# A change to a kernel

A Trainium2 kernel in raw Bass. Each change is traced through the code before it is run; then its result is given, and at the end why.

## The inputs

From the reference program:

~~~python
D_MODEL = 1024
BATCH = 1
SEQ = 512
DEPTH = 1
SSM_WIDTH = D_MODEL // 2
SSM_GROUP = 16
SSM_GROUPS = SSM_WIDTH // SSM_GROUP
SSM_STATE = 64
DT_MIN = 1e-3
DT_MAX = 1e-1
N_HEADS = 8
HEAD_DIM = 64
ATTN_WIDTH = N_HEADS * HEAD_DIM
IDX_HEADS = 8
IDX_DIM = 64
TOPK_KEYS = 256
Q_BLOCK = 128
N_EXPERTS = 32
TOP_K = 4
D_FF = D_MODEL
SWIGLU_LIMIT = 7.0
SWIGLU_ALPHA = 1.702
MOE_BLOCK = 128
N_BRANCHES = 2
LN_EPS = 1e-5
DEEPNORM_ALPHA = (2 * DEPTH) ** 0.25
DEEPNORM_BETA = (8 * DEPTH) ** -0.25
IN_SIZES = (SSM_WIDTH, ATTN_WIDTH, ATTN_WIDTH, ATTN_WIDTH, IDX_HEADS * IDX_DIM, IDX_DIM, IDX_HEADS, N_BRANCHES * D_MODEL)
IN_WIDTH = SSM_WIDTH + 3 * ATTN_WIDTH + IDX_HEADS * IDX_DIM + IDX_DIM + IDX_HEADS + N_BRANCHES * D_MODEL
kernel_name = "hybrid_s5_dsa_moe_deepnorm"
_drawn_inputs = setup_inputs
def setup_inputs(seed: int = 0) -> dict:
    key = jax.random.key(seed)
    ks = jax.random.split(key, 26)
    f32 = jnp.float32
    def nrm(k, shape, scale):
        return scale * jax.random.normal(k, shape, f32)
    nl, d = DEPTH, D_MODEL
    n_idx = jnp.arange(SSM_STATE, dtype=f32)
    g_shape = (nl, SSM_GROUPS, SSM_STATE)
    return {
        "x": nrm(ks[0], (BATCH, SEQ, d), 1.0),
        "ln_in_g": 1.0 + nrm(ks[1], (d,), 0.02),
        "ln_in_b": nrm(ks[2], (d,), 0.02),
        "w_in": nrm(ks[3], (nl, d, IN_WIDTH), d ** -0.5),
        "b_gate": nrm(ks[4], (nl, N_BRANCHES * d), 0.02),
        "lam_re": -0.5 + nrm(ks[5], g_shape, 0.01),
        "lam_im": math.pi * n_idx + nrm(ks[6], g_shape, 0.01),
        "log_dt": jax.random.uniform(ks[7], (nl, SSM_GROUPS), f32, math.log(DT_MIN), math.log(DT_MAX)),
        "b_re": nrm(ks[8], (nl, SSM_GROUPS, SSM_STATE, SSM_GROUP), (2 * SSM_GROUP) ** -0.5),
        "b_im": nrm(ks[9], (nl, SSM_GROUPS, SSM_STATE, SSM_GROUP), (2 * SSM_GROUP) ** -0.5),
        "c_re": nrm(ks[10], (nl, SSM_GROUPS, SSM_GROUP, SSM_STATE), 0.5),
        "c_im": nrm(ks[11], (nl, SSM_GROUPS, SSM_GROUP, SSM_STATE), 0.5),
        "d_skip": nrm(ks[12], (nl, SSM_GROUPS, SSM_GROUP), 1.0),
        "w_glu": nrm(ks[13], (nl, SSM_WIDTH, 2 * d), SSM_WIDTH ** -0.5),
        "w_attn_proj": nrm(ks[14], (nl, ATTN_WIDTH, d), ATTN_WIDTH ** -0.5),
        "w_o": nrm(ks[15], (nl, d, d), DEEPNORM_BETA * d ** -0.5),
        "ln1_g": 1.0 + nrm(ks[16], (nl, d), 0.02),
        "ln1_b": nrm(ks[17], (nl, d), 0.02),
        "w_router": nrm(ks[18], (nl, d, N_EXPERTS), d ** -0.5),
        "b_router": nrm(ks[19], (nl, N_EXPERTS), 0.01),
        "w_up": nrm(ks[20], (nl, N_EXPERTS, d, 2 * D_FF), d ** -0.5),
        "b_up": nrm(ks[21], (nl, N_EXPERTS, 2 * D_FF), 0.02),
        "w_down": nrm(ks[22], (nl, N_EXPERTS, D_FF, d), DEEPNORM_BETA * D_FF ** -0.5),
        "b_down": nrm(ks[23], (nl, N_EXPERTS, d), 0.02),
        "ln2_g": 1.0 + nrm(ks[24], (nl, d), 0.02),
        "ln2_b": nrm(ks[25], (nl, d), 0.02),
    }
def setup_inputs(seed=0):
    import zlib
    import numpy as np
    out = dict(_drawn_inputs(seed))
    spreads = {}
    factors = {'b_gate': 24.376,
     'lam_re': 64.0,
     'b_router': 3.365,
     'b_up': 8.0,
     'b_down': 6.424,
     'ln2_g': 8.141,
     'ln2_b': 8.007,
     'b_re': 3.373,
     'b_im': 2.874,
     'c_re': 3.028,
     'c_im': 3.312}
    for name, (base, spread) in spreads.items():
        noise = np.random.default_rng([zlib.crc32(name.encode()), seed]).standard_normal(out[name].shape)
        drawn = base * np.exp(spread * noise) if base else spread * noise
        out[name] = jnp.asarray(drawn.astype(out[name].dtype))
    for name, factor in factors.items():
        out[name] = (out[name] * factor).astype(out[name].dtype)
    return out
~~~

## The kernel

This version passes the check below. Parts that the changes do not touch are left out, as marked.

~~~python
from contextlib import ExitStack
import concourse.bass as bass
from concourse import mybir
ACT = mybir.ActivationFunctionType
ALU = mybir.AluOpType
AXL = mybir.AxisListType
F32 = mybir.dt.float32
F32R = mybir.dt.float32r
BF16 = mybir.dt.bfloat16
I32 = mybir.dt.int32
U32 = mybir.dt.uint32
P = 128
SEQ = 512
DM = 1024
TT = SEQ // P
# ... lines 16 to 23 left out
NE = 32
TOPK = 4
DFF = 1024
BLK = 96
# ... lines 28 to 49 left out
MASKED = -3.0e38
# ... lines 51 to 59 left out
        self.engine, self.sem, self.n, self.base = engine, sem, 0, None
# ... lines 61 to 64 left out
def build(nc, a, out):
# ... lines 66 to 76 left out
    with ExitStack() as ctx:
        def sb(name, shape, dt=F32):
            return ctx.enter_context(nc.sbuf_tensor(name, shape, dt))
        def sem(name):
            return ctx.enter_context(nc.semaphore(name))
# ... lines 82 to 97 left out
        qiT = sb("qiT", [P, 4, SEQ])
# ... lines 99 to 104 left out
        gb = sb("gb", [P, 2, DM])
# ... lines 106 to 112 left out
        mvx = sb("mvx", [P, TT, 2])
        rsx = sb("rsx", [P, TT, 2])
        eps = sb("eps", [P, 1])
        half_pi = sb("half_pi", [P, 1])
        stats = sb("stats", [P, 2, 6])
        mv = sb("mv", [P, 2])
        rstd = sb("rstd", [P, 2])
# ... lines 120 to 123 left out
        at_scr = -(-nc.sbuf_base // 32) * 32
        scr = sb("scr", [P, 16, SEQ])
# ... lines 126 to 141 left out
        gates = sb("gates", [P, TT, TOPK])
# ... lines 143 to 146 left out
        before = sb("before", [P, P], BF16)
# ... lines 148 to 152 left out
        addr = sb("addr", [P, TT, TOPK])
        addr_i = sb("addr_i", [P, TT * TOPK], I32)
        more_i = sb("more_i", [P, MORE_TILES * TOPK], I32)
        code = sb("code", [P, TT * TOPK], I32)
# ... lines 157 to 160 left out
        row_now = sb("row_now", [BLK, 1], I32)
        tok_out = sb("tok_out", [BLK, 1], I32)
        gate_now = sb("gate_now", [BLK, 1])
# ... lines 164 to 179 stand in the diff
        hT_hi = over("hT_hi", [P, KD, SEQ], F32R, at_scr, 4 * 4 * SEQ)
# ... lines 181 to 186 stand in the diff
        mix_lo, mix_hi = (over(f"mix_{q}", [P, KD, SEQ], F32R, at_ring, 4 * (4 + r) * CHUNK)
                          for r, q in enumerate(("lo", "hi")))
        wo_raw = [ring[:, c, :].rearrange("p (k n) -> p k n", k=KD) for c in (0, 3)]
# ... lines 190 to 192 left out
        split_at = [(at_ring, 4 * PART * (NRAW + 2 * r)) for r in range(NSPLIT - 1)] + [(at_scr, 0)]
        w_hi = [over(f"w_hi{r}", [P, PART], F32R, *where) for r, where in enumerate(split_at)]
        w_lo = [over(f"w_lo{r}", [P, PART], F32R, where[0], where[1] + 4 * PART) for r, where in enumerate(split_at)]
        x_hi, x_lo = (over(f"x_{q}", [P, KD, BLK], F32R, at_u, 4096 * r) for r, q in enumerate(("hi", "lo")))
        a_hi, a_lo = (over(f"a_{q}", [P, KD, BLK], F32R, at_v, 4096 * r) for r, q in enumerate(("hi", "lo")))
        act_s = far[0:BLK, 0:2, :]
        sig = [qiT[0:BLK, r, :] for r in range(2)]
        swl = [qiT[0:BLK, 2 + r, :] for r in range(2)]
        ysb = far[0:BLK, 2:4, :]
        ps = [ctx.enter_context(nc.psum_tensor(f"ps{i}", [P, 512], F32)) for i in range(8)]
# ... lines 203 to 218 left out
        s_one = sem("row_space_cleared")
        s_d, s_a, s_g = sem("vector_steps"), sem("scalar_steps"), sem("pool_steps")
        s_xhat, s_rstd, s_var = sem("xhat_ready"), sem("std_ready"), sem("var_ready")
# ... lines 222 to 240 left out
        s_h1, s_h1T, s_h1e, s_lgt, s_lgfree = (sem("h1_ready"), sem("h1_transposed"), sem("h1T_ready"),
                                               sem("router_done"), sem("router_taken"))
        s_v8, s_ge = sem("top_ready"), sem("gate_exp_ready")
        s_h1row = sem("h1_rows_written")
        s_chosen, s_cnt, s_adr = sem("chosen_ready"), sem("counts_done"), sem("addresses_ready")
# ... lines 246 to 254 stand in the diff
        s_hi, s_lo = sem("upper_parts_ready"), sem("part_split")
        s_sig, s_act = sem("sigmoid_ready"), sem("act_ready")
# ... lines 257 to 274 left out
            tiles += [("at", i, "v")]
# ... lines 276 to 308 left out
        def _(sp):
# ... lines 310 to 339 left out
            for n in range(1, NFRONT):
                chunk(n)
                if n == 1:
                    for r, nm in enumerate(("ln_in_g", "ln_in_b")):
                        sp.dma_start(gb[:, r, :], a[nm].partition_broadcast(P)).then_inc(s_gb1, 16)
# ... lines 345 to 351 stand in the diff
                src = a["w_up"][0, bass.ds(e, 1), P * p:P * p + P, :].rearrange("o p n -> p (o n)")
                sp.dma_start(raw_of(c), src).then_inc(s_raw[(AHEAD + c) % NRAW], 16)
            def down(t, c, e, p):
                src = a["w_down"][0, bass.ds(e, 1), 2 * P * p:2 * P * p + 2 * P, :].rearrange("o (p k) n -> p (o k n)", k=2)
# ... lines 356 to 361 left out
            sp.wait_ge(s_scat, 16 * TT * TOPK)
# ... lines 363 to 369 left out
            with sp.Fori(0, final) as i:
                now = sp.value_load(etab_i[0:1, bass.ds(i, 1)], min_val=0, max_val=NE - 1)
                later = sp.value_load(etab_i[0:1, bass.ds(i + 1, 1)], min_val=0, max_val=NE - 1)
# ... lines 373 to 378 left out
            now = sp.value_load(etab_i[0:1, bass.ds(final, 1)], min_val=0, max_val=NE - 1)
# ... lines 380 to 392 left out
        def _(pool):
# ... lines 394 to 396 left out
            g.affine_select(out=ident[:, :], in_=ident[:, :], compare_op=ALU.not_equal, fill=1.0, base=0,
                            pattern=[[-1, P]], channel_multiplier=1).then_inc(s_const, 1)
            step(g.iota(tcol_i[:, :], pattern=[[1, SEQ]], base=0, channel_multiplier=0))
            g.tensor_copy(tcol[:, :], tcol_i[:, :]).then_inc(s_const, 1)
            pool.wait_ge(s_const, 2)
            for j in range(SJ):
# ... lines 403 to 406 left out
                lo = turn[:, 1, :]
                step(g.tensor_scalar(r, tcol[:, :], tau, ROUND, ALU.mult, ALU.add))
                step(g.tensor_scalar(r, r, ROUND, None, ALU.subtract))
                pool.wait_ge(s_prod, 2 * j + 2)
                step(g.tensor_tensor(f, f, r, ALU.subtract))
                step(g.tensor_tensor(f, f, lo, ALU.add))
# ... lines 413 to 415 left out
            step(g.affine_select(out=before[:, :], in_=before[:, :], compare_op=ALU.is_gt, fill=0.0, base=0,
                                 pattern=[[1, P]], channel_multiplier=-1))
            step(g.memset(empty[:, :], NOROW))
# ... lines 419 to 427 stand in the diff
            for t in range(TT):
                step(g.tensor_tensor(h[:, t, :], h[:, t, :], gb[:, 0, :], ALU.mult))
                g.tensor_tensor(h[:, t, :], h[:, t, :], gb[:, 1, :], ALU.add).then_inc(s_hrow, 1)
                pool.wait_ge(s_hrow, t + 1)
            pool.wait_ge(s_far0, 1)
            g.affine_select(out=far[:, 0, :], in_=far[:, 0, :], compare_op=ALU.is_ge, fill=FAR, base=0,
                            pattern=[[-1, SEQ]], channel_multiplier=1).then_inc(s_masked, 1)
            def gate_lo(g_tile):
                pool.wait_ge(s_whi, g_tile + 1)
                w = wg_lo[:, (5 + g_tile // 4) % 2, :, P * (g_tile % 4):P * (g_tile % 4) + P]
                g.tensor_tensor(w, gate_weights(g_tile), wg_hi[:, g_tile % 2], ALU.subtract).then_inc(s_wlo, 1)
            pool.wait_ge(s_wi, 1)
            pool.wait_ge(s_hThi, 1)
            g.tensor_tensor(hT_lo[:, 4:8, :], hT[:, 4:8, :], hT_hi[:, 4:8, :], ALU.subtract).then_inc(s_hTlo_g, 1)
# ... lines 442 to 447 left out
            for i in range((TT - 1) * HEADS):
                if i % HEADS == HEADS - 1:
                    t = i // HEADS + 1
                    pool.wait_ge(s_relufree, HEADS * t)
                    g.affine_select(out=score[:, t % 2, P * t:P * t + P], in_=score[:, t % 2, P * t:P * t + P],
                                    compare_op=ALU.is_ge, fill=MASKED, base=0, pattern=[[-1, P]],
# ... lines 454 to 462 left out
            for m in range(16):
# ... lines 464 to 470 left out
                g.tensor_tensor(glu_part(wg_lo[:, slot].rearrange("p (k r) n -> p k r n", r=2), m), w,
                                wglu_hi[:, m % 8], ALU.subtract).then_inc(s_glulo, 1)
                pool.wait_ge(s_glulo, m + 1)
            for n in range(2 * KD):
                r, k = n // KD, n % KD
                pool.wait_ge(s_wohi, n + 1)
# ... lines 477 to 486 stand in the diff
            def write_first(t):
                pool.wait_ge(s_adr, t + 1)
                for k in range(TOPK):
                    c = TOPK * t + k
                    g.indirect_dma_start(first_list, bass.IndirectOffsetOnAxis(ap=addr_i[:, c:c + 1], axis=0),
                                         code[:, c:c + 1], None, bounds_check=BLK * NE - 1,
# ... lines 493 to 502 stand in the diff
            final = pool.value_load(etab_i[0:1, NB:NB + 1], min_val=NE - 1, max_val=NB - 2)
            pool.wait_ge(s_h1row, 16 * TT)
            zero, last_tok, last_row = (pool.alloc_register(x) for x in ("nothing", "last_token", "last_gate"))
            pool.reg_mov(zero, 0)
            def gather(i):
                pool.wait_ge(s_tnow, i + 1)
                pool.reg_add(last_tok, zero, SEQ - 1)
                g.indirect_dma_start(xg[:, :], None, h1_rows,
                                     bass.IndirectOffsetOnAxis(ap=tok_now[:, 0:1], axis=0),
                                     bounds_check=last_tok, oob_is_err=False).then_inc(s_gat, 16)
            def gates_in(i):
                pool.wait_ge(s_rnow, i + 1)
                pool.reg_add(last_row, zero, SEQ * TOPK - 1)
                g.indirect_dma_start(gate_now[:, :], None, gate_rows,
                                     bass.IndirectOffsetOnAxis(ap=row_now[:, 0:1], axis=0),
                                     bounds_check=last_row, oob_is_err=False).then_inc(s_ggat, 16)
            def rows_out(i):
                pool.wait_ge(s_ysb, i * 2 + 3)
                pool.reg_add(last_tok, zero, SEQ - 1)
                g.indirect_dma_start(sum_rows, bass.IndirectOffsetOnAxis(ap=tok_out[:, 0:1], axis=0),
                                     ysb.rearrange("p a b -> p (a b)"), None, bounds_check=last_tok,
                                     oob_is_err=False, compute_op=ALU.add).then_inc(s_yout, 16)
# ... lines 525 to 528 left out
            for c in range(MORE_TILES * TOPK):
                if c % TOPK == 0:
                    pool.wait_ge(s_adr_m, c // TOPK + 1)
                g.indirect_dma_start(more_list, bass.IndirectOffsetOnAxis(ap=more_i[:, c:c + 1], axis=0),
                                     code[:, FIRST + c:FIRST + c + 1], None, bounds_check=BLK * BTAIL - 1,
                                     oob_is_err=False).then_inc(s_scat_m, 16)
            pool.wait_ge(s_scat_m, 16 * MORE_TILES * TOPK)
# ... lines 536 to 548 left out
        def _(act):
            s = nc.scalar
            step = Steps(act, s_a)
            for row, src in ((0, a["lam_re"][0].rearrange("(j w) n -> j (w n)", w=2)),
# ... lines 553 to 557 left out
                act.dma_start(ptin[row:row + src.shape[0], :], src).then_inc(s_ptl, 16)
            act.dma_start(ldt[2 * SJ:3 * SJ, :], a["log_dt"][0].rearrange("(j w) -> j w", w=2)).then_inc(s_ptl, 16)
            act.wait_ge(s_ptT, 1)
            s.activation(ptab[:, :], ps[2][:, 0:NPAR], ACT.Copy).then_inc(s_ptab, 1)
            for t in range(TT):
                act.wait_ge(s_var, t + 1)
                s.activation(rsx[:, t, 0:1], mvx[:, t, 1:2], ACT.Sqrt, bias=eps[:, 0:1]).then_inc(s_rstd, 1)
# ... lines 565 to 568 left out
            for k in range(KD):
                act.wait_ge(s_lnT, k + 1)
                s.activation(hT[:, k, :], ps[4 + k % 4][:, :], ACT.Identity, scale=gbc[:, 0, k:k + 1],
                             bias=gbc[:, 1, k:k + 1]).then_inc(s_hT, 1)
# ... lines 573 to 575 left out
            s.activation(spw[:, 7, :], spw[:, 6, :], ACT.Sin, scale=-1.0, bias=half_pi[:, 0:1]).then_inc(s_sc, 1)
            def phase_products(j):
# ... lines 578 to 581 left out
                s.activation(phase[:, j % 2, :], tcol[:, :], ACT.Copy, scale=spw[:, 21, j:j + 1]).then_inc(s_prod, 1)
                s.activation(turn[:, 1, :], tcol[:, :], ACT.Copy, scale=spw[:, 22, j:j + 1]).then_inc(s_prod, 1)
            def trigs(j):
# ... lines 585 to 591 left out
                s.activation(trig[:, j % 2, 0, :], trig[:, j % 2, 0, :], ACT.Sin, scale=-TWO_PI,
                             bias=half_pi[:, 0:1]).then_inc(s_phfree, 1)
# ... lines 594 to 625 left out
            for q in range(8):
                act.wait_ge(s_bbT, q + 1)
                r, qq = q // 4, q % 4
                s.activation(bT[:, r, qq, :], ps[4 + q % 4][:, 0:P], ACT.Copy).then_inc(s_bT, 1)
# ... lines 630 to 636 left out
            def gate_hi(g):
                c = 5 + g // 4
                act.wait_ge(s_w[c % 2], 16 * (c // 2 + 1))
                s.activation(wg_hi[:, g % 2], gate_weights(g), ACT.Copy).then_inc(s_whi, 1)
            act.wait_ge(s_far0, 1)
            s.activation(hT_hi[:, :, :], hT, ACT.Copy).then_inc(s_hThi, 1)
# ... lines 643 to 655 left out
            while tiles[n][0] == "g":
                take(n)
                n += 1
                if g_done == 13:
                    act.wait_ge(s_far, TT - 1)
                    act.wait_ge(s_gelu, 4)
                    s.activation(u_hi[:, :, :], uT[:, :, :], ACT.Copy).then_inc(s_uhi, 1)
# ... lines 663 to 665 left out
            def exps(i):
# ... lines 667 to 670 left out
                s.activation(prob[:, i % 2, 0:NQT[t]], logit[:, i % 2, 0:NQT[t]], ACT.Exp, scale=HD ** -0.5,
                             bias=amax[:, i % 2:i % 2 + 1], accum_out=rsum[:, t, hh:hh + 1]).then_inc(s_pr, 1)
            def keep_pT(i):
# ... lines 674 to 677 left out
                s.activation(pT[:, i % 2, 0:NQT[t]], ps[7][:, 0:NQT[t]], ACT.Copy).then_inc(s_pT, 1)
            for i in range(len(STEPS) + 2):
# ... lines 680 to 683 left out
                if i % 4 == 3 and n < first_tile["at"]:
                    take(n)
                    n += 2
                if i >= 2 and STEPS[i - 2][1] == HEADS - 1:
                    t = STEPS[i - 2][0]
                    act.wait_ge(s_oTp, t + 1)
                    s.activation(qiT[:, :, P * t:P * t + P], ps[3][:, :].rearrange("p (k q) -> p k q", k=4),
                                 ACT.Copy).then_inc(s_oT, 1)
            while n < first_tile["at"]:
# ... lines 693 to 695 left out
            for r, nm in enumerate(("ln1_g", "ln1_b")):
                act.dma_start(gb[:, r, :], a[nm][0].partition_broadcast(P)).then_inc(s_gb2, 16)
            wait_chunk(act, 12)
            for i in range(KD):
                if i == KD // 2:
                    act.wait_ge(s_w1o, 16)
                for n in (2 * i, 2 * i + 1):
                    s.activation(wo_hi[n // KD][:, n % KD, :], wo_raw[n // KD][:, n % KD, :], ACT.Copy)\
                        .then_inc(s_wohi, 1)
                act.wait_ge(s_mix, i + 1)
                s.activation(mix_hi[:, i, :], mixT[:, i, :], ACT.Copy).then_inc(s_mixhi, 1)
            def hi(t, c):
                act.wait_ge(s_raw[(AHEAD + c) % NRAW], (t * 2 + (AHEAD + c) // NRAW) * 16 + 16)
# ... lines 709 to 731 stand in the diff
                act.dma_start(h1_rows.rearrange("(t p) d -> p t d", p=P)[:, t, :], h[:, t, :]).then_inc(s_h1row, 16)
                for r in range(2):
                    act.wait_ge(s_h1T, 2 * t + r + 1)
                    if t > 0:
                        act.wait_ge(s_lgt, t)
                    s.activation(hT1[:, 4 * r:4 * r + 4, :], ps[6 + r][:, :].rearrange("p (k q) -> p k q", k=4),
                                 ACT.Copy).then_inc(s_h1e, 1)
                act.wait_ge(s_v8, t + 1)
                s.activation(all_exp[:, t, :], lg[:, :], ACT.Exp, bias=gneg[:, 0:1])
                s.activation(gates[:, t, :], rt8[:, t, 0:TOPK], ACT.Exp, bias=gneg[:, 0:1],
                             accum_out=gsum[:, 0:1]).then_inc(s_ge, 1)
            for r, nm in enumerate(("ln2_g", "ln2_b")):
                act.dma_start(gb[:, r, :], a[nm][0].partition_broadcast(P)).then_inc(s_gb3, 16)
            act.wait_ge(s_gts, TT)
            act.dma_start(gate_rows.rearrange("(t p k) o -> p t (k o)", t=TT, k=TOPK), gates[:, :, :]).then_inc(s_grow, 16)
            act.wait_ge(s_gdT, 1)
            s.activation(gdT, ps[3][0:NE, :], ACT.Copy).then_inc(s_gdTe, 1)
            act.wait_ge(s_tab, 1)
            final = act.value_load(etab_i[0:1, NB:NB + 1], min_val=NE - 1, max_val=NB - 2)
            def T_hi(dst, half, job, bank):
                act.wait_ge(s_tr, job + 1)
                s.activation(dst[:, 4 * half:4 * half + 4, :].rearrange("p k t -> p (k t)"), ps[bank][:, 0:4 * BLK],
                             ACT.Copy).then_inc(s_thi, 1)
            def sigm(t, c):
                act.wait_ge(s_cu, part_no(t, c) + 1)
                for half in range(2):
                    s.activation(sig[half], ps[half][0:BLK, :], ACT.Sigmoid, scale=SWI).then_inc(s_sig, 1)
# ... lines 759 to 764 stand in the diff
            hi(-1, 15)
            for half in range(2):
                T_hi(x_hi, half, 2 + half, 6 + half)
# ... lines 768 to 782 left out
            def y_back(t, c):
                act.wait_ge(s_ggat, t * 16 + 16)
                act.wait_ge(s_cu, part_no(t, c) + 1)
                for r in range(2):
                    s.activation(ysb[:, r, :], ps[4 + r][0:BLK, :], ACT.Copy, scale=gate_now[:, 0:1]).then_inc(s_ysb, 1)
# ... lines 788 to 792 left out
            for t in range(TT):
                act.wait_ge(s_var, 2 * TT + t + 1)
                s.activation(rsx[:, t, 0:1], mvx[:, t, 1:2], ACT.Sqrt, bias=eps[:, 0:1]).then_inc(s_rstd, 1)
        @block.vector
        def _(dve):
            d = nc.vector
# ... lines 799 to 812 stand in the diff
                    step(d.bn_stats(stats[:, r, :], h[:, t, 512 * r:512 * r + 512]))
                d.bn_aggr(mvx[:, t, :], stats[:, :, :]).then_inc(s_var, 1)
                dve.wait_ge(s_var, t + 1)
            def shift(t):
                dve.wait_ge(s_rstd, t + 1)
                step(d.reciprocal(rsx[:, t, 1:2], rsx[:, t, 0:1]))
                d.tensor_scalar(h[:, t, :], h[:, t, :], mvx[:, t, 0:1], rsx[:, t, 1:2], ALU.subtract, ALU.mult)\
                    .then_inc(s_xhat, 1)
            dve.wait_ge(s_ptl, 7 * 16)
            d.tensor_copy(ptin[2 * SJ:3 * SJ, :].rearrange("j (w n) -> j w n", w=2),
                          ldt[2 * SJ:3 * SJ, :].unsqueeze(2).to_broadcast([SJ, 2, STATES])).then_inc(s_ptx, 1)
# ... lines 824 to 833 left out
            step(d.tensor_scalar(W(8), W(3), 1.0 / TWO_PI, ROUND, ALU.mult, ALU.add))
            step(d.tensor_scalar(W(8), W(8), ROUND, None, ALU.subtract))
            for c in (PI_C1, PI_C2, PI_C3):
                step(d.scalar_tensor_tensor(W(3), W(8), -c, W(3), ALU.mult, ALU.add))
            d.tensor_scalar(W(4), W(3), PI_SAFE, -PI_SAFE, ALU.min, ALU.max).then_inc(s_th, 1)
            step(d.tensor_scalar(W(20), W(3), 1.0 / TWO_PI, None, ALU.mult))
            step(d.tensor_scalar(W(21), W(20), ROUND14, None, ALU.add))
            step(d.tensor_scalar(W(21), W(21), ROUND14, None, ALU.subtract))
            d.tensor_tensor(W(22), W(20), W(21), ALU.subtract).then_inc(s_tau, 1)
            dve.wait_ge(s_sc, 2)
            step(d.tensor_tensor(W(9), W(2), W(7), ALU.mult))
            step(d.tensor_scalar(W(9), W(9), 1.0, None, ALU.subtract))
# ... lines 846 to 848 left out
            step(d.tensor_tensor(W(11), W(11), W(12), ALU.add))
            step(d.reciprocal(W(11), W(11)))
            for dst, (p0, q0), (p1, q1), op in ((14, (9, lr), (10, li), ALU.add), (15, (10, lr), (9, li), ALU.subtract)):
# ... lines 852 to 856 left out
            cr, ci = (spw[:, q, :].unsqueeze(2).to_broadcast([P, SJ, GROUP]) for q in (14, 15))
# ... lines 858 to 860 left out
            for r, (x0, x1, op) in enumerate(((cr, ci, ALU.subtract), (ci, cr, ALU.add))):
                step(d.tensor_tensor(tmp[:, 0], x0, braw[:, 0], ALU.mult))
                step(d.tensor_tensor(tmp[:, 1], x1, braw[:, 1], ALU.mult))
                for w in range(2):
                    rows = slice(64 * w, 64 * w + 64)
# ... lines 866 to 883 left out
            def s5(j):
# ... lines 885 to 907 left out
                d.tensor_tensor(w_im, m[:, 0, :], m[:, 2, :], ALU.add).then_inc(s_st, 1)
                dve.wait_ge(s_st, j + 1)
            def y_out(q):
                dve.wait_ge(s_stfree, 4 * q + 4)
                d.scalar_tensor_tensor(uT[:, q, :], uT[:, q, :], dskip[:, q:q + 1], ps[5 - q % 2][:, :],
                                       ALU.mult, ALU.add).then_inc(s_yfree, 1)
# ... lines 914 to 923 left out
            d.tensor_scalar(far[:, 0, :], tcol[:, :], -1.0, qpos[:, 0:1], ALU.mult, ALU.add).then_inc(s_far0, 1)
            dve.wait_ge(s_wi, 1)
            dve.wait_ge(s_hThi, 1)
            d.tensor_tensor(hT_lo[:, 0:4, :], hT[:, 0:4, :], hT_hi[:, 0:4, :], ALU.subtract).then_inc(s_hTlo, 1)
            step(d.tensor_scalar(wi[:, :, :], wi_ps(ps), HEADS ** -0.5, None, ALU.mult))
            for t in range(1, TT):
# ... lines 930 to 946 left out
                d.scalar_tensor_tensor(far[:, t, 0:nk], far[:, t, 0:nk], qpos[:, t:t + 1], tcol[:, 0:nk],
                                       ALU.add, ALU.subtract).then_inc(s_far, 1)
# ... lines 949 to 951 left out
            d.tensor_tensor(u_lo[:, :, :], uT[:, :, :], u_hi[:, :, :], ALU.subtract).then_inc(s_ulo, 1)
            def logits(i):
# ... lines 954 to 959 left out
                step(d.scalar_tensor_tensor(lgt, far[:, t, 0:nk], -SLOPES[hh] * HD ** 0.5, ps[5 + i % 2][:, 0:nk],
                                            ALU.mult, ALU.add))
# ... lines 962 to 971 left out
            for i in range(len(STEPS) + 2):
# ... lines 973 to 976 left out
                if i >= 2 and STEPS[i - 2][1] == HEADS - 1:
# ... lines 978 to 980 left out
                    step(d.reciprocal(rinv[:, :], rsum[:, t, :]))
                    if t > 0:
                        dve.wait_ge(s_oTp, t)
                    d.tensor_tensor(oq.rearrange("p o (h e) -> p (o h) e", h=HEADS),
                                    ps[2][:, :].rearrange("p (h e) -> p h e", h=HEADS),
                                    rinv[:, :].unsqueeze(2).to_broadcast([P, HEADS, HD]), ALU.mult).then_inc(s_on, 1)
                    dve.wait_ge(s_on, t + 1)
            def mix_lower(i):
                dve.wait_ge(s_mixhi, i + 1)
                d.tensor_tensor(mix_lo[:, i, :], mixT[:, i, :], mix_hi[:, i, :], ALU.subtract).then_inc(s_mixlo, 1)
            for i in range(8):
                n = first_tile["at"] + i
# ... lines 993 to 995 left out
                d.tensor_tensor(mixT[:, i, :], gate[:, i, :], mix_t[:, 0, :], ALU.add).then_inc(s_mix, 1)
# ... lines 997 to 1000 left out
            def first_addresses(t):
# ... lines 1002 to 1004 left out
                step(d.scalar_tensor_tensor(ad, pos[:, t, :], float(NE), tcol[:, 0:NE], ALU.mult, ALU.add))
                for k in range(TOPK):
                    step(d.scalar_tensor_tensor(picked, tcol[:, 0:NE], rif[:, t, k:k + 1], ad, ALU.is_equal, ALU.mult,
                                                accum_out=addr[:, t, k:k + 1]))
                d.tensor_copy(addr_i[:, TOPK * t:TOPK * t + TOPK], addr[:, t, :]).then_inc(s_adr, 1)
                dve.wait_ge(s_adr, t + 1)
            def lo(t, c):
                dve.wait_ge(s_hi, part_no(t, c) + 1)
                d.tensor_tensor(lo_of(c)[:, :], raw_of(c), hi_of(c)[:, :], ALU.subtract).then_inc(s_lo, 1)
            dve.wait_ge(s_hrow, TT)
            dve.wait_ge(s_gb2, 32)
            for t in range(TT):
                for r in range(2):
                    n = 2 * t + r
                    dve.wait_ge(s_wo, n + 1)
# ... lines 1020 to 1033 stand in the diff
                step(d.max(rt8[:, t, :], lg[:, :]))
                step(d.max_index(ri8[:, t, :], rt8[:, t, :], lg[:, :]))
                d.tensor_scalar(gneg[:, :], rt8[:, t, 0:1], -1.0, None, ALU.mult).then_inc(s_v8, 1)
                step(d.tensor_copy(rif[:, t, :], ri8[:, t, :]))
                step(d.tensor_scalar(chosen[:, t, :], tcol[:, 0:NE], rif[:, t, 0:1], None, ALU.is_equal))
                for k in range(1, TOPK):
                    step(d.scalar_tensor_tensor(chosen[:, t, :], tcol[:, 0:NE], rif[:, t, k:k + 1], chosen[:, t, :],
                                                ALU.is_equal, ALU.add))
                d.tensor_copy(chosen_b[:, t, :], chosen[:, t, :]).then_inc(s_chosen, 1)
                dve.wait_ge(s_ge, t + 1)
                step(d.reciprocal(gsum[:, 1:2], gsum[:, 0:1]))
# ... lines 1045 to 1053 left out
            for b in MORE[1:]:
                step(d.scalar_tensor_tensor(more, cnt, float(BLK * b), more, ALU.is_gt, ALU.add))
            step(d.memset(t0, 1.0))
            step(d.tensor_tensor_scan(upto_e, t0, more, 0.0, ALU.mult, ALU.add))
            step(d.tensor_copy(etab[0:1, 0:NE], tcol[0:1, 0:NE]))
            step(d.tensor_tensor(xcmp[:, :, :], upto_e[0:1, :].unsqueeze(1).to_broadcast([1, BTAIL, NE]),
                                 tcol[0:1, 0:BTAIL].unsqueeze(2).to_broadcast([1, BTAIL, NE]), ALU.is_le))
            step(d.reduce_sum(etab[0:1, NE:NB], xcmp[:, :, :], AXL.X))
            step(d.tensor_scalar(etab[0:1, NE:NB], etab[0:1, NE:NB], float(NE - 1), None, ALU.min))
            step(d.tensor_scalar(etab[0:1, NB:NB + 1], upto_e[0:1, NE - 1:NE], float(NE - 1), None, ALU.add))
            d.tensor_copy(etab_i[:, :], etab[:, :]).then_inc(s_tab, 1)
            dve.wait_ge(s_tab, 1)
            step(d.tensor_tensor(t0, upto_e, more, ALU.subtract))
            step(d.tensor_scalar(t0, t0, 1.0, None, ALU.subtract))
            def more_addresses(t):
                ad, f = adw[:, t, 0, :], fw[:, t, :]
                step(d.tensor_scalar(f, pos[:, t, :], float(BLK), None, ALU.is_ge))
                for b in [b for b in MORE[1:] if b * BLK < (t + 1) * P]:
                    step(d.scalar_tensor_tensor(f, pos[:, t, :], float(BLK * b), f, ALU.is_ge, ALU.add))
                step(d.tensor_tensor(ad, t0, f, ALU.add))
                step(d.scalar_tensor_tensor(pos[:, t, :], f, -float(BLK), pos[:, t, :], ALU.mult, ALU.add))
                step(d.scalar_tensor_tensor(ad, pos[:, t, :], float(BTAIL), ad, ALU.mult, ALU.add))
                step(d.tensor_scalar(f, f, 0.5, float(2 * BLK * NB), ALU.is_lt, ALU.mult))
                step(d.tensor_tensor(ad, ad, f, ALU.add))
                for k in range(TOPK):
                    step(d.scalar_tensor_tensor(adw[:, t, 1, :], tcol[:, 0:NE], rif[:, t, k:k + 1], ad, ALU.is_equal,
                                                ALU.mult, accum_out=addr[:, t, k:k + 1]))
                m0 = TOPK * t - FIRST
                d.tensor_copy(more_i[:, m0:m0 + TOPK], addr[:, t, :]).then_inc(s_adr_m, 1)
            for t in range(TT - MORE_TILES, 2):
# ... lines 1084 to 1090 stand in the diff
            for t in range(TT):
                for r in range(2):
                    dve.wait_ge(s_gb, 2 * t + r + 1)
                    d.scalar_tensor_tensor(h[:, t, 512 * r:512 * r + 512], h[:, t, 512 * r:512 * r + 512], ALPHA,
                                           ps[4 + r][:, :], ALU.mult, ALU.add).then_inc(s_gbf, 1)
            lo(-1, 6)
            final = dve.value_load(etab_i[0:1, NB:NB + 1], min_val=NE - 1, max_val=NB - 2)
            def T_lo(dst, upper, half, job, bank):
                dve.wait_ge(s_thi, job + 1)
                four = lambda x: x[:, 4 * half:4 * half + 4, :].rearrange("p k t -> p (k t)")
                d.tensor_tensor(four(dst), ps[bank][:, 0:4 * BLK], four(upper), ALU.subtract).then_inc(s_tlo, 1)
# ... lines 1102 to 1116 left out
            def next_token(i):
                dve.wait_ge(s_gat, i * 16)
                step(d.tensor_copy(slot_now[:, :], slots[:, bass.ds(i, 1)]))
                d.tensor_scalar(tok_now[:, :], slot_now[:, :], 2, None, ALU.arith_shift_right).then_inc(s_tnow, 1)
            def next_row(i):
                dve.wait_ge(s_yout, i * 16 + 16)
                step(d.tensor_copy(row_now[:, :], slots[:, bass.ds(i, 1)]))
# ... lines 1124 to 1129 left out
            lo(-1, 7)
            more_addresses(3)
            for c in range(8, 15):
                lo(-1, c)
            swiglu(-1, 11)
            lo(-1, 15)
# ... lines 1136 to 1139 left out
            def blk(i):
                next_token(i + 2)
                lo(i, 4)
                T_lo(a_lo, a_hi, 0, i * 4 + 4, 6)
                lo(i, 5)
                T_lo(a_lo, a_hi, 1, i * 4 + 5, 7)
                for c in range(6, 10):
                    lo(i, c)
# ... lines 1148 to 1167 left out
            def measure_last(t):
# ... lines 1169 to 1171 left out
                d.bn_aggr(mvx[:, t, :], stats[:, :, :]).then_inc(s_var, 1)
                dve.wait_ge(s_var, 2 * TT + t + 1)
            def shift_last(t):
                dve.wait_ge(s_rstd, 2 * TT + t + 1)
# ... lines 1176 to 1186 left out
        def _(pe):
            mm, tr = nc.tensor.matmul, nc.tensor.transpose
# ... lines 1189 to 1356 left out
                if i % 2 == 0 and i > 0 and n < first_tile["at"]:
# ... lines 1358 to 1370 left out
            def w_out(t):
                for r in range(2):
# ... lines 1373 to 1375 left out
                    for k in range(KD):
# ... lines 1377 to 1380 left out
                        x, o = slice(P * t, P * t + P), ps[2 + i % 4]
                        mm(o[:, :], mix_hi[:, k, x], wo_hi[r][:, k, :], start=k == 0, stop=False)
                        mm(o[:, :], mix_hi[:, k, x], wo_lo[r][:, k, :], start=False, stop=False)
                        ins = mm(o[:, :], mix_lo[:, k, x], wo_hi[r][:, k, :], start=False, stop=k == KD - 1)
                    ins.then_inc(s_wo, 1)
            def route(t):
                pe.wait_ge(s_h1, t + 1)
# ... lines 1388 to 1397 left out
                for k in range(KD):
                    ins = mm(ps[0][:, 0:NE], hT1[:, k, :], w_rt[:, k, :], start=k == 0, stop=k == KD - 1)
                ins.then_inc(s_lgt, 1)
            pe.wait_ge(s_par[3], 32)
            def place(t):
# ... lines 1403 to 1405 left out
                for b in range(t + 1):
                    ins = mm(ps[1][:, 0:NE], before[:, :] if b == t else ones_b[:, :], chosen_b[:, b, :],
# ... lines 1408 to 1418 left out
            for b in range(TT):
                ins = mm(ps[2][:, 0:NE], ones_b[:, :], chosen_b[:, b, :], start=b == 0, stop=b == TT - 1)
            ins.then_inc(s_cnt, 1)
            pe.wait_ge(s_gd, TT)
            for t in range(TT):
# ... lines 1424 to 1430 stand in the diff
                        pe.wait_ge(s_gbf, 2 * t + r - 1)
                    mm(ps[4 + r][:, :], gdT[:, P * t:P * t + P], b_dn[:, 512 * r:512 * r + 512], start=True,
# ... lines 1433 to 1444 left out
            def product(o, xh, xl, c, w, stop, start=False):
                col = slice(w, w + 512)
                mm(o, xh, hi_of(c)[:, col], start=start, stop=False)
                mm(o, xl, hi_of(c)[:, col], start=False, stop=False)
                return mm(o, xh, lo_of(c)[:, col], start=False, stop=stop)
# ... lines 1450 to 1456 stand in the diff
                ins.then_inc(s_cu, 1)
            def down_part(t, c, p):
# ... lines 1459 to 1461 left out
                for k in range(2):
                    for r in range(2):
                        kk = 2 * p + k
                        ins = product(ps[4 + r][0:BLK, :], a_hi[:, kk, :], a_lo[:, kk, :], c, DFF * k + 512 * r,
                                      kk == KD - 1, start=kk == 0)
                ins.then_inc(s_cu, 1)
# ... lines 1468 to 1474 stand in the diff
                        T4(a_cols(c), i * 4 + 4 + c, 6 + c)
                    if c == 6:
# ... lines 1477 to 1482 left out
            for half in range(2):
                for k in range(4):
                    c = 512 * half + P * k
# ... lines 1486 to 1493 stand in the diff
                    pe.wait_ge(s_gat, 32)
                if p >= 6:
# ... lines 1496 to 1506 left out
NAMES = ["x", "ln_in_g", "ln_in_b", "w_in", "b_gate", "lam_re", "lam_im", "log_dt", "b_re", "b_im", "c_re", "c_im",
         "d_skip", "w_glu", "w_attn_proj", "w_o", "ln1_g", "ln1_b", "w_router", "b_router", "w_up", "b_up",
         "w_down", "b_down", "ln2_g", "ln2_b"]
def kernel(**inputs):
# ... lines 1511 to 1519 left out
    out = nc.dram_tensor("out_0", (1, SEQ, DM), F32, kind="ExternalOutput").ap()
# ... lines 1521 to 1523 left out
~~~

## The check

Each version is built for the chip and then run in the instruction-level simulator with its race detector on. The run must end, and the outputs must be finite and agree with the reference within bounds. A version can fail by a data race, a semaphore race, a deadlock, NaN or inf, wrong values, a read of memory that it has not written, or a refusal by the build. The simulator fills memory that was never written with NaN and refuses most reads of bytes that still belong to an earlier tile.

## Change 1, to the kernel above

~~~diff
--- before.py
+++ after.py
@@ -164,16 +164,14 @@
         all_exp = sb("all_exp", [P, TT, NE])
         etab_i = sb("etab_i", [1, NB + 1], I32)
         etab = sb("etab", [1, NB + 1])
-        bias3 = sb("bias3", [96, 2 * DFF], BF16)
-        pick = sb("pick", [96, BLK], BF16)
-        eye96 = sb("eye96", [96, NE])
+        pick = sb("pick", [2 * NE, BLK], F32R)
+        eye2 = sb("eye2", [2 * NE, NE])
         E = scr[:, :, :].rearrange("p a b -> p (a b)")
         xg = E[0:BLK, 6 * DFF:6 * DFF + DM]
         xcmp = far[0:1, 0:2, :].rearrange("o a b -> o (a b)")[:, 0:BTAIL * NE].rearrange("o (b e) -> o b e", e=NE)
-        braw_b = E[0:96, 0:2 * DFF]
-        brem = E[0:96, 2 * DFF:4 * DFF]
-        b_dn = E[0:NE, 5 * DFF:6 * DFF]
-        gdT = E[0:NE, 7 * DFF:7 * DFF + SEQ]
+        braw_b = E[0:2 * NE, 2 * DFF:4 * DFF]
+        b_dn = qiT[0:NE, 0:2, :].rearrange("e a b -> e (a b)")
+        gdT = qiT[0:NE, 2, :]
         hT1 = far[:, 2:4, :].rearrange("p a t -> p (a t)").rearrange("p (k t) -> p k t", k=KD)
         def over(name, shape, dt, tensor_at, offset=0):
             return nc.alloc_sbuf_tensor_at(name, shape, dt, offset=tensor_at + offset)
@@ -181,6 +179,8 @@
         hT_lo = over("hT_lo", [P, KD, SEQ], F32R, at_ring, 4 * 2 * CHUNK)
         wg_hi = over("wg_hi", [P, 2, KD, P], F32R, at_scr, 4 * 12 * SEQ)
         wg_lo = over("wg_lo", [P, 2, KD, 512], F32R, at_ring)
+        b_up_hi = nc.alloc_sbuf_tensor_at("b_up_hi", [2 * NE, 2 * DFF], F32R, offset=at_scr)
+        b_up = nc.alloc_sbuf_tensor_at("b_up", [2 * NE, 2 * DFF], F32R, offset=at_scr + 4 * 4 * DFF)
         u_hi = over("u_hi", [P, 4, SEQ], F32R, at_scr)
         u_lo = over("u_lo", [P, 4, SEQ], F32R, at_u)
         wglu_hi = over("wglu_hi", [P, 8, 4, P], F32R, at_ring, 4 * 2 * CHUNK)
@@ -246,9 +246,9 @@
         s_scat, s_slots = sem("list_written"), sem("slots_loaded")
         s_pos, s_clr, s_adr_m = sem("places_ready"), sem("further_list_cleared"), sem("further_addresses_ready")
         s_scat_m, s_slots_m = sem("further_list_written"), sem("further_slots_loaded")
-        s_bc, s_bs = sem("bias_parts_copied"), sem("bias_rests_ready")
+        s_bhi, s_blo = sem("bias_upper_ready"), sem("bias_lower_ready")
         s_tab = sem("table_ready")
-        s_bias, s_b3l, s_b3 = sem("biases_loaded"), sem("bias_parts_ready"), sem("pick_ready")
+        s_bias, s_bup, s_pick = sem("biases_loaded"), sem("bias_copied"), sem("pick_ready")
         s_gat, s_tnow, s_rnow = sem("rows_gathered"), sem("tokens_picked"), sem("rows_picked")
         s_tr, s_thi, s_tlo = sem("moe_transposed"), sem("transposed_upper"), sem("transposed_lower")
         s_raw = [sem(f"part_loaded{i}") for i in range(NRAW)]
@@ -345,7 +345,7 @@
                     sp.dma_start(w_rt[:, :, :], a["w_router"][0].rearrange("(k p) n -> p k n", p=P)).then_inc(s_par[3], 16)
                     sp.dma_start(b_rt[:, :], a["b_router"][0].partition_broadcast(P)).then_inc(s_par[3], 16)
             sp.wait_ge(s_mix, 8)
-            for r in range(3):
+            for r in range(2):
                 sp.dma_start(braw_b[NE * r:NE * r + NE, :], a["b_up"][0]).then_inc(s_bias, 16)
             sp.dma_start(b_dn, a["b_down"][0]).then_inc(s_bias, 16)
             def up(t, c, e, p):
@@ -419,9 +419,9 @@
             g.dma_start(first_list.rearrange("(p b) o -> p (b o)", p=BLK), empty[:, 0:NE]).then_inc(s_yout, 16)
             g.dma_start(more_list.rearrange("(p b) o -> p (b o)", p=BLK), empty[:, NE:]).then_inc(s_clr, 16)
             step(g.iota(code[:, :], pattern=[[P * TOPK, TT], [1, TOPK]], base=0, channel_multiplier=TOPK))
-            step(g.memset(eye96[:, :], 0.0))
-            for r in range(3):
-                step(g.affine_select(out=eye96[:, :], in_=eye96[:, :], compare_op=ALU.not_equal, fill=1.0,
+            step(g.memset(eye2[:, :], 0.0))
+            for r in range(2):
+                step(g.affine_select(out=eye2[:, :], in_=eye2[:, :], compare_op=ALU.not_equal, fill=1.0,
                                      base=-NE * r, pattern=[[-1, NE]], channel_multiplier=1))
             pool.wait_ge(s_gb1, 32)
             pool.wait_ge(s_lnT, KD)
@@ -477,10 +477,10 @@
                 g.tensor_tensor(wo_lo[r][:, k, :], wo_raw[r][:, k, :], wo_hi[r][:, k, :], ALU.subtract)\
                     .then_inc(s_wolo, 1)
                 pool.wait_ge(s_wolo, n + 1)
-            third = slice(2 * NE, 3 * NE)
-            pool.wait_ge(s_bc, 1)
-            g.tensor_tensor(braw_b, braw_b, brem, ALU.subtract).then_inc(s_bs, 1)
-            pool.wait_ge(s_bs, 1)
+            second = slice(NE, 2 * NE)
+            pool.wait_ge(s_bhi, 1)
+            g.tensor_tensor(b_up[second, :], braw_b[second, :], b_up_hi[second, :], ALU.subtract).then_inc(s_blo, 1)
+            pool.wait_ge(s_blo, 1)
             g.memset(xg[:, :], 0.0).then_inc(s_one, 1)
             g.memset(gate_now[:, :], 0.0).then_inc(s_one, 1)
             pool.wait_ge(s_one, 2)
@@ -493,10 +493,6 @@
                                          oob_is_err=False).then_inc(s_scat, 16)
             pool.wait_ge(s_yout, 16)
             write_first(0)
-            pool.wait_ge(s_scat, 16 * TOPK)
-            pool.wait_ge(s_bc, 2)
-            g.tensor_tensor(braw_b[third, :], braw_b[third, :], brem[third, :], ALU.subtract).then_inc(s_bs, 1)
-            pool.wait_ge(s_bs, 2)
             for t in range(1, TT):
                 write_first(t)
             pool.wait_ge(s_tab, 1)
@@ -709,23 +705,15 @@
                 if not (isinstance(t, int) and part_no(t, c) < NSPLIT):
                     act.wait_ge(s_cu, part_no(t, c) - NSPLIT + 1)
                 s.activation(hi_of(c)[:, :], raw_of(c), ACT.Copy).then_inc(s_hi, 1)
-            second, third = slice(NE, 2 * NE), slice(2 * NE, 3 * NE)
-            act.wait_ge(s_bias, 64)
+            act.wait_ge(s_bias, 48)
             step(s.activation(braw_b[:, DFF:2 * DFF], braw_b[:, DFF:2 * DFF], ACT.Copy, bias=1.0))
-            step(s.activation(bias3[:, :], braw_b, ACT.Copy))
-            s.activation(brem, bias3[:, :], ACT.Copy).then_inc(s_bc, 1)
+            s.activation(b_up_hi[:, :], braw_b, ACT.Copy).then_inc(s_bhi, 1)
+            act.wait_ge(s_bhi, 1)
+            s.activation(b_up[0:NE, :], b_up_hi[0:NE, :], ACT.Copy).then_inc(s_bup, 1)
             for t in range(TT):
                 act.wait_ge(s_var, TT + t + 1)
-                s.activation(rstd[:, 0:1], mv[:, 1:2], ACT.Sqrt, bias=eps[:, 0:1]).then_inc(s_rstd, 1)
-                if t == 1:
-                    act.wait_ge(s_bs, 1)
-                    step(s.activation(bias3[third, :], braw_b[third, :], ACT.Copy))
-                    s.activation(brem[third, :], bias3[third, :], ACT.Copy).then_inc(s_bc, 1)
+                s.activation(rsx[:, t, 0:1], mvx[:, t, 1:2], ACT.Sqrt, bias=eps[:, 0:1]).then_inc(s_rstd, 1)
                 if t == 2:
-                    step(s.activation(bias3[second, :], braw_b[second, :], ACT.Copy))
-                    act.wait_ge(s_bs, 2)
-                    s.activation(bias3[third, :], braw_b[third, :], ACT.Copy).then_inc(s_b3l, 1)
-                if t == 3:
                     for c in range(4, 7):
                         hi(-1, c)
                 act.wait_ge(s_h1, t + 1)
@@ -759,6 +747,7 @@
             act.sem_inc(s_ysb, 1)
             for half in range(2):
                 T_hi(x_hi, half, half, 6 + half)
+            act.wait_ge(s_blo, 1)
             for c in range(7, 15):
                 hi(-1, c)
             sigm(-1, 11)
@@ -799,14 +788,6 @@
             step = Steps(dve, s_d)
             step(d.memset(eps[:, :], EPS))
             step(d.memset(half_pi[:, :], TWO_PI / 4))
-            def norm(row, n, step):
-                for r in range(2):
-                    step(d.bn_stats(stats[:, r, :], row[:, 512 * r:512 * r + 512]))
-                d.bn_aggr(mv[:, :], stats[:, :, :]).then_inc(s_var, 1)
-                dve.wait_ge(s_rstd, n)
-                step(d.reciprocal(rstd[:, 1:2], rstd[:, 0:1]))
-                dve.wait_ge(s_var, n)
-                return d.tensor_scalar(row, row, mv[:, 0:1], rstd[:, 1:2], ALU.subtract, ALU.mult)
             def measure(t):
                 dve.wait_ge(s_x[t], 16)
                 for r in range(2):
@@ -1020,14 +1001,19 @@
                     d.scalar_tensor_tensor(h[:, t, 512 * r:512 * r + 512], h[:, t, 512 * r:512 * r + 512], ALPHA,
                                            ps[2 + n % 4][:, :], ALU.mult, ALU.add).then_inc(s_wofree, 1)
                     dve.wait_ge(s_wofree, n + 1)
-                step(norm(h[:, t, :], TT + t + 1, step))
-                step(d.tensor_tensor(h[:, t, :], h[:, t, :], gb[:, 0, :], ALU.mult))
-                d.tensor_tensor(h[:, t, :], h[:, t, :], gb[:, 1, :], ALU.add).then_inc(s_h1, 1)
+                for r in range(2):
+                    step(d.bn_stats(stats[:, r, :], h[:, t, 512 * r:512 * r + 512]))
+                d.bn_aggr(mvx[:, t, :], stats[:, :, :]).then_inc(s_var, 1)
+                dve.wait_ge(s_rstd, TT + t + 1)
+                step(d.reciprocal(rsx[:, t, 1:2], rsx[:, t, 0:1]))
+                dve.wait_ge(s_var, TT + t + 1)
+                step(d.scalar_tensor_tensor(h[:, t, :], h[:, t, :], mvx[:, t, 0:1], gb[:, 0, :], ALU.subtract, ALU.mult))
+                d.scalar_tensor_tensor(h[:, t, :], h[:, t, :], rsx[:, t, 1:2], gb[:, 1, :], ALU.mult, ALU.add)\
+                    .then_inc(s_h1, 1)
                 if t > 0:
                     first_addresses(t - 1)
                 if t == TT - 1:
-                    for c in range(4, 6):
-                        lo(-1, c)
+                    lo(-1, 4)
                 dve.wait_ge(s_lgt, t + 1)
                 d.tensor_tensor(lg[:, :], b_rt[:, :], ps[0][:, 0:NE], ALU.add).then_inc(s_lgfree, 1)
                 dve.wait_ge(s_lgfree, t + 1)
@@ -1084,7 +1070,8 @@
                 more_addresses(t)
             def pick_expert(i):
                 e = i if isinstance(i, int) else dve.value_load(etab_i[0:1, bass.ds(i, 1)], min_val=0, max_val=NE - 1)
-                d.tensor_copy(pick[:, :], eye96[:, bass.ds(e, 1)].to_broadcast([96, BLK])).then_inc(s_b3, 1)
+                d.tensor_copy(pick[:, :], eye2[:, bass.ds(e, 1)].to_broadcast([2 * NE, BLK])).then_inc(s_pick, 1)
+            lo(-1, 5)
             dve.wait_ge(s_slots, 16)
             dve.wait_ge(s_h1row, 16 * TT)
             d.tensor_scalar(tok_now[:, :], slots[:, 0:1], 2, None, ALU.arith_shift_right).then_inc(s_tnow, 1)
@@ -1424,7 +1411,7 @@
                 ins = tr(ps[3][0:NE, P * t:P * t + P], chosen[:, t, :], ident[:, :])
             ins.then_inc(s_gdT, 1)
             pe.wait_ge(s_gdTe, 1)
-            pe.wait_ge(s_bias, 64)
+            pe.wait_ge(s_bias, 48)
             for t in range(TT):
                 for r in range(2):
                     if t > 0:
@@ -1450,7 +1437,7 @@
             def up_part(t, c, p):
                 if p == 0:
                     for n in range(4):
-                        mm(ps[n][0:BLK, :], pick[:, :], bias3[:, 512 * n:512 * n + 512], start=True, stop=False)
+                        mm(ps[n][0:BLK, :], pick[:, :], b_up[:, 512 * n:512 * n + 512], start=True, stop=False)
                 pe.wait_ge(s_lo, part_no(t, c) + 1)
                 for n in range(4):
                     ins = product(ps[n][0:BLK, :], x_hi[:, p, :], x_lo[:, p, :], c, 512 * n, p == KD - 1)
@@ -1468,7 +1455,7 @@
             def blk(i):
                 pe.wait_ge(s_act, i * 2 + 2)
                 pe.wait_ge(s_tlo, i * 4 + 4)
-                pe.wait_ge(s_b3, i + 2)
+                pe.wait_ge(s_pick, i + 2)
                 for c in range(8):
                     up_part(i, c, c)
                     if c < 2:
@@ -1486,8 +1473,9 @@
                     ins = tr(ps[6 + half][:, BLK * k:BLK * k + BLK], xg[:, c:c + P], ident[0:BLK, 0:BLK])
                 ins.then_inc(s_tr, 1)
             pe.wait_ge(s_tlo, 2)
-            pe.wait_ge(s_b3, 1)
-            pe.wait_ge(s_b3l, 1)
+            pe.wait_ge(s_pick, 1)
+            pe.wait_ge(s_bup, 1)
+            pe.wait_ge(s_blo, 1)
             for p in range(8):
                 up_part(-1, p + 4, p)
                 if p == 6:
~~~

### Trace

1. The diff, hunk by hunk.
 - Buffers: `bias3` (bf16), `eye96` and `brem` go. `pick` becomes [64, 96] F32R, `eye2` is [64, 32]. `braw_b` moves to E floats 2048:4096, 64 rows. `b_dn` moves to `qiT[0:32, 0:2]`, `gdT` to `qiT[0:32, 2]`.
 - Overlays: `b_up_hi` at scr byte 0, `b_up` at scr byte 16384.
 - Semaphores: `s_bhi`, `s_blo`, `s_bup`, `s_pick` replace `s_bc`, `s_bs`, `s_b3l`, `s_b3`.
 - SP: two `b_up` loads plus `b_dn`, so `s_bias` ends at 48.
 - Pool: `eye2` built with two selects; one subtract into `b_up` rows 32:64; the mid-stream scatter wait and second subtract go.
 - ACT: one upper-part copy, one copy to `b_up` rows 0:32; `rsx`/`mvx` for the middle norm; `hi(-1, 4..6)` moves from t == 3 to t == 2; new wait `s_blo` before `hi(-1, 7)`.
 - DVE: `norm` removed, two fused ops instead; `lo(-1, 5)` moves after the address work.
 - PE: waits renamed, 48 for 64, bias product uses `pick` and `b_up`.

2. scr map. scr is 16·512 = 8192 floats. `b_up_hi` covers 0:2048, `braw_b` 2048:4096, `b_up` 4096:6144, `xg` 6144:7168. These are disjoint. The freed `b_dn` place (5120:6144) lies inside `b_up`, and `b_dn` is no longer there.

3. Split slots. The last entry of `split_at` is `(at_scr, 0)`. Each part is 2·1024 = 2048 floats, so the last `w_hi` covers 0:2048 and its `w_lo` 2048:4096. Does that destroy biases too early? `hi(-1, 4..6)` are parts 0, 1, 2; the wait on s_raw fits NRAW = 6 with 12 parts per block, which puts three split pairs behind 6 raw parts in a 6-chunk ring and makes NSPLIT 4. Thus `hi(-1, 7)` is the first to write scr. Pool's read of `b_up_hi` and `braw_b` is covered by `act.wait_ge(s_blo, 1)` just before it. ACT's own read of `b_up_hi[0:NE]` is earlier, and ACT learns that it is complete through DVE: DVE waits for ACT's later `s_rstd` increments, and ACT waits for the `s_h1` that DVE then raises. DVE's `lo(-1, 7)` follows `s_hi`, so the overwrite of `braw_b` is ordered too. `b_up` at 4096:6144 is outside both and survives the Fori.

4. Bias arithmetic. ACT adds 1.0 to columns 1024:2048 of all 64 rows, under `step`. `b_up_hi` = rounded value. Rows 0:32 of `b_up` are the upper part; rows 32:64 are `braw_b - b_up_hi`. `pick` column for expert e has ones at rows e and 32 + e, from `eye2` with bases 0 and -32. The product gives upper + remainder. Operands are both F32R, K = 64, M = 96, N = 512, one bank each. Pool touches only SBUF, starting at partition 32. Legal.

5. Semaphore counts. Three DMAs give 48; ACT and PE wait for 48. `s_bhi` 1, `s_bup` 1 and `s_blo` 1 each have one increment and waits for 1. PE waits `s_pick` 1, then `i + 2`: 1 for the block at i = 0 minus one, 2 at i = 0, matching one increment per `pick_expert`. Could Pool block? It needs only `s_bhi`, which ACT raises before its norm loop. Clean.

6. Raw bias loads in the new place. SP issues after `s_mix` 8. Could a 4096-float tensor still be read in 2048:4096? The earlier version loaded 0:2048 and 5120:6144 at the same point, leaving no contiguous 4096 floats of scr for `mixT`, `wo_hi` or `wo_lo`. Smaller views in lines 126 to 146 are left out.

7. qiT reuse. Its last earlier content is the attention output read by PE in the projection tiles; `s_mix` 8 comes after those. `gdT` is written by ACT after `s_gdT`, later on PE. `sig` overwrites `b_dn` only in `sigm(-1, 11)`, after `s_cu` 8 from PE. The bias products were issued before, and matmuls complete in program order as the Trainium skill's TensorE page states. `swl` over `gdT` also comes only after `s_cu` 8. Ordered.

8. Middle norm. For t = 0: `bn_aggr` takes `s_var` to 5, ACT waits 5, writes `rsx[:, 0, 0:1]`, raises `s_rstd` to 5; DVE waits 5. At t = 3 both reach 8; the last norm waits 9 upward. (h - mean)·g, then ·rstd + b equals the old expression. The DVE same-engine dependencies go through `step` or the `s_var` wait; `gb` is covered by `s_gb2` 32. `mv` and `rstd` have no printed users left.

9. The moved `hi`. At t == 2 ACT has `s_var` 7, so w_out(2) is finished, but not necessarily w_out(3). With CHUNK = 4096 floats, `w_hi1` begins at ring float 16384, which is `mix_lo`; `w_hi2` begins at 20480, which is `mix_hi`. Does w_out(3) still read these? At t == 3 `s_var` 8 used to guarantee not. Now the only remaining gate is `act.wait_ge(s_raw[...])` in `hi`: 16 on slots 0, 1, 2, whose loads SP issues behind lines 356 to 361 or nearby, left out. Raw slots 0 to 5 cover ring chunks 0 to 2, chunk 0 being `wo_raw[0]`; the homes of `wo_hi` and `wo_lo` are left out too. If SP waits for the full `s_wo` before those loads, the gate carries; if only for `wo_lo`, ACT may write `mix_lo` under PE.

10. If it does carry, is there a cycle? ACT at t == 2 would wait for w_out(3). Four banks and `s_wofree` fit w_out running one tile ahead of route, so w_out(3) does not need ACT's transposed copies of tile 2. The call order lies in lines 1408 to 1418, left out.

11. `hi(-1, 4)` over chunk 3 (`wo_raw[1]`): any finished w_out tile implies all `wo_lo` parts exist. For the reads of `wo_raw[1]` this is closed by `s_var`; whether w_out(3) still reads a `wo_lo` there depends on its home, which is left out.

12. `lo(-1, 5)` later. It needs `s_hi` 2, raised by ACT at t == 2. Nothing printed before it on DVE depends on parts loaded beyond the first six; SP's reload of slot 1 merely comes later.

13. Pool's removed `pool.wait_ge(s_scat, 16 * TOPK)` only protected the second subtract's timing. Scatters write distinct list entries, and SP still waits `16 * TT * TOPK`.

14. Weighing. Arithmetic, counts and scr overlays hold. The riskiest new access is ACT writing `w_hi1`/`w_hi2` over `mix_lo`/`mix_hi` at t == 2; only the `s_raw` wait can close it, through an SP wait that is not printed. A data race is the main alternative, a deadlock from the same move the next. No printed line shows a fault that must occur, so the forecast leans to a pass, with reserve.

Verdict before the run: it passes the check (chance of passing: 63 in 100).

### Result

The version passed the check. It also gave the right result on a Trainium2 chip.

## Why change 1 passed

A near version failed with a data race:

~~~text
RaceCondition: Serialization hazard (Pool instruction with Q7 core 0 writing SBUF partitions 32-47 then Pool instruction with Q7 core 2 writing SBUF partitions 32-47): the earlier instruction is Pool instruction #177 and engine Pool is only synchronized with Pool instructions through #176 when the current instruction issues; two Q7 cores both reading, or both writing, the same 16 SBUF partitions at the same time can corrupt data and hang the Pool engine (seen on trn2 hardware). Make the Pool engine wait for the earlier instruction's completion before it issues the current one.
Earlier instruction:
[cut]
~~~

From that version to this one:

~~~diff
--- before.py
+++ after.py
@@ -481,4 +481,5 @@
             pool.wait_ge(s_bhi, 1)
             g.tensor_tensor(b_up[second, :], braw_b[second, :], b_up_hi[second, :], ALU.subtract).then_inc(s_blo, 1)
+            pool.wait_ge(s_blo, 1)
             g.memset(xg[:, :], 0.0).then_inc(s_one, 1)
             g.memset(gate_now[:, :], 0.0).then_inc(s_one, 1)
~~~

The easiest place to break is the Pool engine's new bias subtract. `second = slice(NE, 2 * NE)` makes its operands start at partition 32, so Q7 cores are counted from there and core 0 writes partitions 32-47 of `b_up`. The next Pool instruction, `g.memset(xg[:, :], 0.0)`, starts at partition 0, so there core 2 writes partitions 32-47. The bytes differ (`b_up` is E floats 4096:6144, `xg` 6144:7168), but the message's rule concerns two cores on the same 16 partitions, not shared bytes. The Trainium skill's GPSIMD page adds that one Pool instruction does not hold back the next.

`pool.wait_ge(s_blo, 1)` between them closes this, since `s_blo` is raised only by the subtract's completion. The near version lacks exactly that line. Its message gives core 0 then core 2 writing 32-47, with Pool synchronized only through #176 while #177 is open. It does not print the code of #177, but the added wait is met only by the subtract's completion, which makes #177 the subtract; the Pool instruction that follows it in the code is the `xg` memset.

Before the subtract, the last `pool.wait_ge(s_wolo, n + 1)` has finished the preceding subtract. In the older kernel the subtract covered `braw_b` from partition 0 and was followed by `pool.wait_ge(s_bs, 1)`.

The trace in hindsight. The forecast was right, but the line that the near version's run shows to be decisive was never examined. Step 4 notes Pool "starting at partition 32" and stops at "Legal"; step 5 counts `s_blo` without asking what Pool's own wait orders. Steps 2, 4 and 8 carry the pass from printed lines; step 3 also rests on part numbers, sizes and slot counts that it inferred, and step 5 on `pick_expert` calls that are left out.

Step 9's doubt, ACT writing `w_hi1` and `w_hi2` over `mix_lo` and `mix_hi` once `s_var` is 7 rather than 8, rested on left-out SP lines, and step 10's tile order was a guess. The pass reports neither a race nor a deadlock there; which unseen line orders them stays unprinted. Step 6 also leaned on left-out views.

To carry over. When a change makes a Pool compute instruction start at a different partition from its Pool neighbour, recount the Q7 cores from each start partition and look for a Pool wait on the earlier one's completion between them, even if their bytes are disjoint.
